# PSUM bank choice for the factor transposes of the attention merge and for the last output projection

A Trainium2 kernel in Tile, reviewed for correctness before it was run.

## The reference

~~~python
import math
import jax, jax.numpy as jnp
from jax import lax
import numpy as np
D_MODEL = 1024
BATCH = 1
SEQ = 1024
DEPTH = 2
N_MIXERS = 2
N_A_LAYERS = (DEPTH + 1) // 2
N_B_LAYERS = DEPTH // 2
CHUNK = 128
GATE_WIDTH = D_MODEL
GATE_GROUPS = 8
GATE_GROUP_DIM = GATE_WIDTH // GATE_GROUPS
WINDOW_DILATIONS = ((128, 1), (512, 4), (2048, 16))
N_DIL_GROUPS = len(WINDOW_DILATIONS)
ATT_HEADS = 8
HEAD_DIM = 64
ATT_WIDTH = ATT_HEADS * HEAD_DIM
N_BUCKETS = 32
MAX_EXACT = N_BUCKETS // 2
REL_MAX_DISTANCE = max(w for w, _ in WINDOW_DILATIONS)
D_FF = 4 * D_MODEL
EPS = 1e-6
NEG_INF = -1e30
kernel_name = "interleaved_gmlp_dilated_attention_trunk"
def _rms_norm(x, g):
    xf = x.astype(jnp.float32)
    y = xf * lax.rsqrt(jnp.mean(xf * xf, axis=-1, keepdims=True) + EPS)
    return (y * g.astype(jnp.float32)).astype(x.dtype)
def _layer_norm(x, g, b):
    xf = x.astype(jnp.float32)
    mu = jnp.mean(xf, axis=-1, keepdims=True)
    xc = xf - mu
    y = xc * lax.rsqrt(jnp.mean(xc * xc, axis=-1, keepdims=True) + EPS)
    return (y * g.astype(jnp.float32) + b.astype(jnp.float32)).astype(x.dtype)
def _t5_bucket(distance):
    small = distance < MAX_EXACT
    nf = jnp.maximum(distance, 1).astype(jnp.float32)
    large = MAX_EXACT + (jnp.log(nf / MAX_EXACT) / math.log(REL_MAX_DISTANCE / MAX_EXACT)
                         * (N_BUCKETS - MAX_EXACT)).astype(jnp.int32)
    large = jnp.minimum(large, N_BUCKETS - 1)
    return jnp.where(small, distance, large)
def _chunk_gating_mixer(h, w_in, ln_g, ln_b, w_s, b_s, w_out):
    B_, S_, _ = h.shape
    uv = jax.nn.gelu(h @ w_in, approximate=False)
    u, v = jnp.split(uv, 2, axis=-1)
    v = _layer_norm(v, ln_g, ln_b)
    nc = S_ // CHUNK
    v = v.reshape(B_, nc, CHUNK, GATE_GROUPS, GATE_GROUP_DIM)
    causal = jnp.tril(jnp.ones((CHUNK, CHUNK), dtype=bool))
    w = jnp.where(causal[None], w_s, 0.0)
    mixed = jnp.einsum('gts,bnsgc->bntgc', w, v) + b_s.T[None, None, :, :, None]
    gate = mixed.reshape(B_, S_, GATE_WIDTH)
    return (u * gate) @ w_out
def _dilated_group(q, k, v, bias_table, window, dilation):
    B_, S_, H, hd = q.shape
    blk = window // dilation
    span = blk * dilation
    Sp = -(-S_ // span) * span
    nb = Sp // span
    def split(t):
        t = jnp.pad(t, ((0, 0), (0, Sp - S_), (0, 0), (0, 0)))
        return t.reshape(B_, nb, blk, dilation, H, hd)
    def with_prev(t):
        prev = jnp.pad(t, ((0, 0), (1, 0), (0, 0), (0, 0), (0, 0), (0, 0)))[:, :-1]
        return jnp.concatenate([prev, t], axis=2)
    qb = split(q)
    kc = with_prev(split(k))
    vc = with_prev(split(v))
    s = jnp.einsum('bnqrhc,bnkrhc->bnrhqk', qb, kc) * (HEAD_DIM ** -0.5)
    rel = blk + jnp.arange(blk)[:, None] - jnp.arange(2 * blk)[None, :]
    band = (rel >= 0) & (rel <= blk)
    bucket = _t5_bucket(jnp.clip(rel, 0, blk) * dilation)
    bias = jnp.transpose(bias_table[bucket], (2, 0, 1))
    first = (jnp.arange(nb)[:, None, None] == 0) & (jnp.arange(2 * blk)[None, None, :] < blk)
    valid = band[None] & ~first
    logits = jnp.where(valid[None, :, None, None], s + bias[None, None, None], NEG_INF)
    m = jnp.max(logits, axis=-1)
    p = jnp.exp(logits - m[..., None])
    den = jnp.sum(p, axis=-1)
    num = jnp.einsum('bnrhqk,bnkrhc->bnqrhc', p, vc)
    num = num.reshape(B_, Sp, H, hd)[:, :S_]
    den = jnp.transpose(den, (0, 1, 4, 2, 3)).reshape(B_, Sp, H)[:, :S_]
    m = jnp.transpose(m, (0, 1, 4, 2, 3)).reshape(B_, Sp, H)[:, :S_]
    return num, den, m
def _dilated_attention_mixer(h, w_qkv, w_out, rel_bias):
    B_, S_, _ = h.shape
    qkv = (h @ w_qkv).astype(jnp.float32).reshape(B_, S_, 3, N_DIL_GROUPS, ATT_HEADS, HEAD_DIM)
    rb = rel_bias.astype(jnp.float32)
    nums, dens, maxs = [], [], []
    for g, (window, dil) in enumerate(WINDOW_DILATIONS):
        n_, d_, m_ = _dilated_group(qkv[:, :, 0, g], qkv[:, :, 1, g], qkv[:, :, 2, g],
                                    rb[:, g * ATT_HEADS:(g + 1) * ATT_HEADS], window, dil)
        nums.append(n_)
        dens.append(d_)
        maxs.append(m_)
    m_all = jnp.max(jnp.stack(maxs), axis=0)
    scales = [jnp.exp(m_ - m_all) for m_ in maxs]
    num_sum = sum(n_ * c[..., None] for n_, c in zip(nums, scales))
    den_sum = sum(d_ * c for d_, c in zip(dens, scales))
    o = (num_sum / den_sum[..., None]).astype(h.dtype).reshape(B_, S_, ATT_WIDTH)
    return o @ w_out
def setup_inputs(seed: int = 0) -> dict:
    key = jax.random.key(seed)
    ks = jax.random.split(key, 16)
    f32 = jnp.float32
    nrm = lambda k, shape, s: jax.random.normal(k, shape, f32) * s
    qkv_cols = 3 * N_DIL_GROUPS * ATT_HEADS * HEAD_DIM
    return {
        "x": jax.random.normal(ks[0], (BATCH, SEQ, D_MODEL), f32),
        "mix_norm_g": 1.0 + nrm(ks[1], (DEPTH, D_MODEL), 0.05),
        "mlp_norm_g": 1.0 + nrm(ks[2], (DEPTH, D_MODEL), 0.05),
        "final_norm_g": 1.0 + nrm(ks[3], (D_MODEL,), 0.05),
        "a_w_in": nrm(ks[4], (N_A_LAYERS, D_MODEL, 2 * GATE_WIDTH), D_MODEL ** -0.5),
        "a_ln_g": 1.0 + nrm(ks[5], (N_A_LAYERS, GATE_WIDTH), 0.05),
        "a_ln_b": nrm(ks[6], (N_A_LAYERS, GATE_WIDTH), 0.02),
        "a_w_s": nrm(ks[7], (N_A_LAYERS, GATE_GROUPS, CHUNK, CHUNK), CHUNK ** -0.5),
        "a_b_s": 1.0 + nrm(ks[8], (N_A_LAYERS, GATE_GROUPS, CHUNK), 0.1),
        "a_w_out": nrm(ks[9], (N_A_LAYERS, GATE_WIDTH, D_MODEL), GATE_WIDTH ** -0.5),
        "b_w_qkv": nrm(ks[10], (N_B_LAYERS, D_MODEL, qkv_cols), D_MODEL ** -0.5),
        "b_w_out": nrm(ks[11], (N_B_LAYERS, ATT_WIDTH, D_MODEL), ATT_WIDTH ** -0.5),
        "rel_bias": nrm(ks[12], (N_BUCKETS, N_DIL_GROUPS * ATT_HEADS), 0.5),
        "w_up": nrm(ks[13], (DEPTH, D_MODEL, D_FF), D_MODEL ** -0.5),
        "w_down": nrm(ks[14], (DEPTH, D_FF, D_MODEL), D_FF ** -0.5),
    }
def reference(x, mix_norm_g, mlp_norm_g, final_norm_g, a_w_in, a_ln_g, a_ln_b, a_w_s, a_b_s,
              a_w_out, b_w_qkv, b_w_out, rel_bias, w_up, w_down):
    h = x
    for layer in range(DEPTH):
        y = _rms_norm(h, mix_norm_g[layer])
        j = layer // N_MIXERS
        if layer % N_MIXERS == 0:
            y = _chunk_gating_mixer(y, a_w_in[j], a_ln_g[j], a_ln_b[j], a_w_s[j], a_b_s[j], a_w_out[j])
        else:
            y = _dilated_attention_mixer(y, b_w_qkv[j], b_w_out[j], rel_bias)
        h = h + y
        y = _rms_norm(h, mlp_norm_g[layer])
        h = h + jnp.square(jax.nn.relu(y @ w_up[layer])) @ w_down[layer]
    return _rms_norm(h, final_norm_g)
_drawn_inputs = setup_inputs
def setup_inputs(seed=0):
    import zlib
    import numpy as np
    out = dict(_drawn_inputs(seed))
    spreads = {}
    factors = {'a_ln_g': 2.7, 'a_ln_b': 6.621}
    for name, (base, spread) in spreads.items():
        noise = np.random.default_rng([zlib.crc32(name.encode()), seed]).standard_normal(out[name].shape)
        drawn = base * np.exp(spread * noise) if base else spread * noise
        out[name] = __import__('jax').numpy.asarray(drawn.astype(out[name].dtype))
    for name, factor in factors.items():
        out[name] = (out[name] * factor).astype(out[name].dtype)
    return out
~~~

## The kernel before

This version passed the check below.

Parts that the change does not touch are left out, as marked.

~~~python
from contextlib import ExitStack, nullcontext
from itertools import chain
import numpy as np
import concourse.bass as bass
import concourse.tile as tile
from concourse import mybir
from concourse._compat import with_exitstack
from concourse.masks import make_identity
F32 = mybir.dt.float32
F32R = mybir.dt.float32r
AF = mybir.ActivationFunctionType
ALU = mybir.AluOpType
PSUM = bass.MemoryType.PSUM
DRAM = bass.MemoryType.DRAM
P = 128
D = 1024
S = 1024
HALF = 512
KT = D // P
EPS = 1e-6
NEG = 1e30
BIG = 3.0e38
DIL = (1, 4, 16)
VEC = 384
# ... lines 25 to 31 left out
class Flow:
    def __init__(self):
        self.t, self.side = 0.0, []
    def add(self, gen, after=0.0):
        self.side.append([gen, (None, self.t + after)])
    def pe(self, ns):
# ... lines 38 to 71 left out
ORDER = (1, 2, 0)
COL = 0.422
TRANSPOSE = 115.0
PRIO = 60
WARM = 11
MMB = 3
OPEN = 5
WHOLE = 6
FIRST = 6
LATER = (2, 4, 6)
CALM = (1600.0, 1600.0, 1200.0, 1600.0)
PREPARED = ((1, 2, 3, 4, 5, 6), (7,))
APART = 11
BESIDE = (8, 9, 10)
STEPS = (5, 3)
ROOTS = ((0, 7, 0, 1, 0), (1, 7, 0, 1, 2))
GATE, ROWS, RB, SPREAD = 6, 10000, 5, 10000
NARROW = 68
ASIDE = {768: (4,)}
EARLY = 4
PACE = (1700.0, 1800.0, 3000.0)
LAT = dict(sum=2600.0, rms=2600.0, tile=1600.0, gate=8500.0, soft=5500.0, turn=4200.0, fe=1300.0, v=2000.0, qk=4200.0, merge=2600.0, out=700.0, fex=3.0, ve=1600.0, vd=6000.0, ex=18000.0, ones=900.0)
@with_exitstack
def trunk(ctx: ExitStack, tc: tile.TileContext, xT, w_u, w_v, w_o, w_s, b_s, w_qkv, w_vt, w_bo, rel,
# ... lines 96 to 98 left out
    const = ctx.enter_context(tc.tile_pool(name="const", bufs=1))
    slots = ctx.enter_context(tc.tile_pool(name="slots", bufs=37))
    wpool = ctx.enter_context(tc.tile_pool(name="wpool", bufs=8))
    tpool = ctx.enter_context(tc.tile_pool(name="tpool", bufs=13))
    small = ctx.enter_context(tc.tile_pool(name="small", bufs=3))
    psm = ctx.enter_context(tc.tile_pool(name="psm", bufs=MMB, space=PSUM))
    psa = ctx.enter_context(tc.tile_pool(name="psa", bufs=8 - MMB, space=PSUM))
    dram = ctx.enter_context(tc.tile_pool(name="dram", bufs=2, space=DRAM))
    ctx.enter_context(tc.manual_schedule(engines={mybir.EngineType.PE}))
    def temp():
        return tpool.tile([P, HALF], F32, tag="t", name="t")
    def spare():
        return tpool.tile([P, HALF], F32, tag="b", name="b", bufs=2)
    def rtemp():
        return tpool.tile([P, HALF], F32R, tag="t", name="tr")
    def slot(shape=(P, S), dtype=F32, name="s"):
        return slots.tile(list(shape), dtype, tag="s", name=name)
# ... lines 116 to 127 left out
    def wpair(name="wp"):
        return Pair(wpool.tile([P, 2, HALF], F32R, tag="w", name=name))
    def raw():
        return tpool.tile([P, HALF], F32, tag="r", name="r", bufs=4)
# ... lines 132 to 138 left out
    def mm_bank():
        return psm.tile([P, HALF], F32, tag="mm", name="mm")
    def at_bank():
        return psa.tile([P, HALF], F32, tag="at", name="at")
# ... lines 143 to 151 left out
    vec = const.tile([P, 7, KT], F32, name="vec")
    nc.scalar.dma_start(vec, vecs)
    ident = const.tile([P, P], F32, name="ident")
    make_identity(nc, ident)
    ones = const.tile([P, P], F32, name="ones")
    nc.vector.memset(ones, 1.0)
    scalars = small.tile([P, 2], F32, name="scalars", bufs=1)
    eps, warm = scalars[:, 0:1], scalars[:, 1:2]
    nc.vector.memset(eps, EPS)
    power = small.tile([P, 4], F32, name="power", bufs=1)
# ... lines 162 to 164 left out
    idle = psa.tile([P, HALF], F32, tag="at", name="idle")
# ... lines 166 to 170 left out
    def weight(src, own=None):
        lo = wpool.tile([P, D], F32R, tag="w", name="wlo")
        hi = wpool.tile([P, D], F32R, tag="w", name="whi")
# ... lines 174 to 186 left out
    KCOLS = [blk(k) for k in range(KT)]
    roots = []
    def rsqrt(src, scale, out=None, power_of=True):
        n = src.shape[1]
        if power_of:
            v = small.tile([P, n], F32, tag="rv", name="rv")
            nc.vector.tensor_scalar(v, src, scale, EPS, op0=ALU.mult, op1=ALU.add)
            q = small.tile([P, n], F32, tag="rq", name="rq") if out is None else out
            roots.append(nc.gpsimd.tensor_tensor(q, v, power[:, 0:n], op=ALU.pow).ins)
            return q
        sd = small.tile([P, n], F32, tag="sd", name="sd")
        nc.scalar.activation(sd, src, AF.Sqrt, bias=eps, scale=scale)
        v = small.tile([P, n], F32, tag="rv", name="rv")
        nc.vector.tensor_scalar(v, src, scale, EPS, op0=ALU.mult, op1=ALU.add)
        r = small.tile([P, n], F32, tag="rr", name="rr")
        nc.vector.reciprocal(r, sd)
        a = small.tile([P, n], F32, tag="ra", name="ra")
        nc.vector.tensor_tensor(a, r, v, op=ALU.mult)
        nc.vector.scalar_tensor_tensor(a, a, -0.5, r, op0=ALU.mult, op1=ALU.mult)
        q = small.tile([P, n], F32, tag="rq", name="rq") if out is None else out
        nc.vector.scalar_tensor_tensor(q, a, 1.5, r, op0=ALU.add, op1=ALU.mult)
        return q
    class Square:
# ... lines 210 to 235 left out
        def sums(self):
# ... lines 237 to 239 left out
            self.total()
        def rms(self, out=None, power_of=False):
            with tc.high_priority(offset=PRIO):
                return rsqrt(self.ps[:, 0:self.n // P], 1.0 / D, out, power_of)
# ... lines 244 to 272 left out
    SEVEN = (1, 5, 7, 6, 2, 3, 4)
    def three(bank, w, c, x, start, stop, own=slice(0, HALF), **kw):
        matmul(bank, w.hi[:, c], x.hi[:, own], start=start, stop=False, **kw)
        matmul(bank, w.hi[:, c], x.lo[:, own], start=False, stop=False, **kw)
        matmul(bank, w.lo[:, c], x.hi[:, own], start=False, stop=stop, **kw)
    def product(bank, w, xs, more=False):
        for k, x in enumerate(xs):
            three(bank, w, blk(k), x, not more and k == 0, k == len(xs) - 1, skip_group_check=True)
# ... lines 281 to 402 left out
    wd = {(i, p): dram.tile([P, 2, HALF], F32, name=f"wd{i}_{p}", bufs=1) for i in (*sum(PREPARED, BESIDE), APART) for p in SEVEN}
# ... lines 404 to 434 left out
    LATE = {("dl", 0, a): w_dl[0, a] for a in range(4)}
# ... lines 436 to 438 left out
    LATE_DL = {("dl", 1, a): w_dl[1, a] for a in range(4)}
    wl = {key: dram.tile([P, 2, HALF], F32, name="wl" + "_".join(map(str, key)), bufs=1) for key in (*LATE, *LATE_DL)}
# ... lines 441 to 444 left out
    def save():
        for dst, t in unsaved:
            nc.sync.dma_start(dst, t.bitcast(F32))
        unsaved.clear()
    def placed(dst, held):
        lo, r = held
        hi = rtemp()
# ... lines 452 to 509 left out
    rs = const.tile([P, 8], F32, name="rs")
# ... lines 511 to 555 left out
    def spatial():
        for n in range(8):
            yield v_done[n], 600
            v = vg[n]
            st = small.tile([P, 2, 6], F32, tag="bn", name="bn")
            for i in range(2):
                nc.vector.bn_stats(st[:, i, :], v[:, i * HALF:(i + 1) * HALF])
            mv = small.tile([P, 2], F32, tag="mv", name="mv")
# ... lines 564 to 597 left out
    for gi, chunks in enumerate(((0, 1, 2), (3, 4, 5), (6, 7))):
        banks = {}
        for k in range(KT):
# ... lines 601 to 604 left out
            if gi == 0:
                scaled(0, k)
            with tc.issue_after(roots[0] if k == 1 else gelus[5]) if gi == 1 and k else nullcontext():
                w = weight(w_v[k])
            if gi == 0:
# ... lines 610 to 615 left out
                if k == 7:
                    with tc.issue_after(begun[RB]):
                        nc.scalar.dma_start(rb.rearrange("p m t -> p (m t)"), b_s.partition_broadcast(P))
                    with tc.issue_after(gate_split[0]), tc.issue_after(gate_split[1]):
                        for i in range(3):
                            scaled(1, i, False)
            if gi == 1:
                if k == 0:
# ... lines 624 to 630 left out
            if k == 0:
                for i, n in enumerate(chunks):
                    for f in range(2):
                        banks[n, f] = mm_bank() if 2 * i + f >= 6 - MMB else at_bank()
            order = [(e, i, n, f) for i, n in enumerate(chunks) for f in range(2) for e in range(3)]
            if gi == 0 and k == 0:
                order.sort(key=lambda t: (t[0], t[3]))
            for e, i, n, f in order:
                x, c = ys[n // 4][k], blk(n % 4)
                matmul(banks[n, f], x[e == 1][:, c], w[e == 2][:, half(f)], start=(k == 0 and e == 0),
                       stop=(k == 7 and e == 2))
                if e == 2:
                    flow.pump()
                if (gi, k, i, f, e) in ROOTS:
# ... lines 645 to 647 left out
                    flow.add(spread_rms(gi), SPREAD)
                if k == 7 and e == 2 and f == 1 and (i or gi == 2):
                    v_out(banks, chunks[:i + 1])
    def u_out(m, s, ps):
# ... lines 652 to 667 left out
    for tiles in ((0, 1, 2), (3,), (4,), (5, 6, 7)):
# ... lines 669 to 671 left out
        for s in range(2):
            for i, m in enumerate(tiles):
                b = mm_bank()
                mm(b, w[i], KCOLS, ys[s])
                flow.until(lambda: gated[4 * s + 3].t is not None)
# ... lines 677 to 681 left out
    for tiles in ((0, 1), (2,), (3,), (4, 5, 6, 7)):
        w = [weight(w_o[m]) for m in tiles]
        for s in range(2):
            for i, m in enumerate(tiles):
                b = mm_bank()
                mm(b, w[i], KCOLS, us[s])
                add_h(m, half(s), b)
# ... lines 689 to 694 left out
    def hidden_tile(k, what):
        if (k, what) not in hidden:
            hidden[k, what] = dram.tile([P, HALF], F32, tag=f"hid{k}_{what}", name=f"hid{k}_{what}", bufs=1)
# ... lines 698 to 716 left out
    def mlp(layer, x, first, last, stored=None):
# ... lines 718 to 723 left out
        for s in range(2):
            banks = [at_bank() if (n < 2) == (s == 1) else mm_bank() for n in range(4)]
            if s == 0:
                banks = [mm_bank() if n < 3 else at_bank() for n in range(4)]
            order = [(j, k) for j in range(2) for k in range(4)] if s == 0 else [(j, k) for k in range(4) for j in range(2)]
            for n, (j, k) in enumerate(order):
# ... lines 730 to 734 left out
            for b, (q, i) in zip(banks, tiles):
                c[q, i, s] = temp()
                with tc.high_priority(offset=PRIO):
                    squared(c[q, i, s], b)
                if s and i and q == 0:
                    held_terms(q)
            if s == 0:
# ... lines 742 to 745 left out
        def opening(q, w, more):
            a = mm_bank()
            product(a, w[1], x.t[1])
            if q > 2:
# ... lines 750 to 752 left out
            if q == 2:
                with tc.issue_after(evacuated):
                    more()
            d = at_bank()
            product(d, w[5], x.t[5])
            if q > 2:
# ... lines 759 to 761 left out
            if q == 2:
                with tc.issue_after(evacuated):
                    t4 = x.last()
                    more()
            b = at_bank()
            product(b, w[6], x.t[6])
            if q > 2:
                more()
            nc.vector.tensor_tensor(u, u, b, op=ALU.add)
            e = at_bank()
            product(e, w[7], x.t[7])
            if q > 2:
# ... lines 774 to 797 left out
        for q in range(2, 16):
# ... lines 799 to 801 left out
            def more():
                forward()
                calls[0] += 1
                if q >= OPEN and calls[0] in LATER:
                    save()
                    next(coming_late[layer], None)
                if q == 15 and calls[0] == 7:
                    save()
            more()
            if q < OPEN:
                c11, c21, c12, c22 = opening(q, w, more)
            else:
                a = at_bank()
                product(a, w[1], x.t[1])
                more()
                sums = mm_bank()
                with tc.high_priority(offset=PRIO):
                    nc.scalar.activation(sums, a, AF.Copy)
                if down:
                    down.take(14, held, SEVEN[:4])
                d = at_bank()
                product(d, w[5], x.t[5])
                more()
                c22 = temp()
                nc.scalar.activation(c22, d, AF.Copy)
                if down:
                    down.take(14, held, SEVEN[4:])
                product(sums, w[6], x.t[6], True)
                more()
# ... lines 831 to 854 left out
            elif q == 14:
                held = hidden_terms(q, c11, c21, c12, c22, temp(), False)
            else:
                kept(q, {(0, 0): c11, (1, 0): c21, (0, 1): c12, (1, 1): c22})
# ... lines 859 to 861 left out
    class Down:
# ... lines 863 to 869 left out
        def weights(self, t, **kw):
            a, ks = self.todo[t]
            runs = []
            for k in (self.order[i] for i in ks):
                if runs and k == runs[-1][1]:
                    runs[-1][1] += 1
                else:
# ... lines 877 to 893 left out
        def run(self, w):
            for t, (a, ks) in enumerate(self.todo):
# ... lines 896 to 905 left out
                def then(evacuated, p):
                    with tc.issue_after(evacuated) if t < 3 else nullcontext():
                        more()
                        self.inputs(t + 1, (p,))
                    if self.layer == 0 and 5 <= t < 17 and p in STEPS:
                        save()
                        next(beside, None)
                if t == 16:
                    self.ends(0)
                a_ = mm_bank()
                product(a_, w[1], xs(1))
                if t < 4:
# ... lines 918 to 921 left out
                else:
                    more()
                    sums = mm_bank()
                    nc.scalar.activation(sums, a_, AF.Copy)
                    self.inputs(t + 1, (1,))
                d = at_bank()
                product(d, w[5], xs(5))
                then(add(1, 1, d), 5)
                e = at_bank()
                product(e, w[7], xs(7))
                then(add(1, 1, e), 7)
                if t == 16:
                    self.ends(1)
                b = at_bank() if t < 4 else sums
                product(b, w[6], xs(6), t >= 4)
                then(nc.vector.tensor_tensor(self.u[a], self.u[a], b, op=ALU.add).ins, 6)
# ... lines 938 to 956 left out
        def close(self, last, stored=None):
            for cols, after in last:
                s, n = cols.start // HALF, cols.stop - cols.start
                own = slice(cols.start - s * HALF, cols.stop - s * HALF)
                sq = Square(cols) if n == HALF else Square(cols, (0, 5, 6))
                for o in range(8):
                    b = mm_bank()
                    for j in range(2):
                        three(b[:, 0:n], self.we[o % 4], blk(2 * (o // 4) + j), self.xe[j, s], j == 0, j == 1, own)
# ... lines 966 to 969 left out
                    sq.add(o)
                after(sq, self.emptied)
    tab = small.tile([33, 24], F32, name="tab", bufs=1)
    nc.vector.memset(tab[32:33, :], NEG)
    nc.scalar.dma_start(tab[0:32, :], rel)
    tabs = [small.tile([33, 24], F32R, name=f"tab{e}", bufs=1) for e in range(2)]
    split(*tabs, tab)
    bvec = dram.tile([8, 3, VEC], F32, name="bvec", bufs=1)
    def bias_rows():
        for g in range(3):
# ... lines 980 to 984 left out
            yield 6000
            ps = at_bank()
            for e, t in enumerate(tabs):
                matmul(ps[0:8, 0:VEC], t[:, 8 * g:8 * g + 8], oh[0:33, 0:VEC], start=e == 0, stop=e == 1)
# ... lines 989 to 991 left out
    def value_weights(r, place=None):
        return [late("vt", k) if ("vt", k) in LATE and r == 0 else (place or wpair)().split(load(w_vt[r, k]))
                for k in range(KT)]
    flow.add(bias_rows(), 120000.0)
    firsts = []
    terms_a = Terms()
    hd = [[dram.tile([P, HALF], F32, name=f"hd{m}_{s}", bufs=1) for s in range(2)] for m in range(KT)]
# ... lines 999 to 1011 left out
                              bass.AP(tensor=bvec.tensor, offset=off, ap=[[1, P], [3 * VEC, 2], [1, 2 * P]]))
        else:
            nc.vector.memset(rev[:, 0:2 * P], NEG)
            for r in range(2):
                nc.sync.dma_start(
                    rev[64 * r:64 * r + 64, 0:2 * P].rearrange("p (a b) -> p a b", a=2)[:, :, 64 - 64 * r:128 - 64 * r],
                    bass.AP(tensor=bvec.tensor, offset=off + 64, ap=[[1, 64], [3 * VEC, 2], [1, 64]]))
        return rev, w
    def bias_turn(rev, w):
        t = spare().rearrange("p (a b) -> p a b", a=2)
        src = rev[:, 0:2 * w]
        nc.vector.tensor_copy(t[:, :, 0:w], bass.AP(tensor=src.tensor, offset=src.offset + w - 1,
                                                    ap=[list(src.ap[0]), [w, 2], [-1, w]]))
        return t
    def permuted(t, s, g):
        d = DIL[g]
        if g == 0:
            return t[:, half(s)]
        n = HALF // d
        return t.rearrange("p (r q) -> p q r", r=d)[:, s * n:(s + 1) * n, :]
    def own(t, g):
        return t if g == 0 else t.rearrange("p (q r) -> p q r", r=DIL[g])
    units = [(hp, g) for hp in range(4) for g in ORDER]
    NU = len(units)
    class Unit:
        pass
    U = []
    for hp, g in units:
        u = Unit()
        u.hp, u.g = hp, g
        u.qk, u.scored, u.v, u.pv = Event(), Event(), Event(), Event()
        U.append(u)
    merged = {(hp, i): Event() for hp in range(4) for i in range(2)}
    rested = [Event() for hp in range(4)]
    valued = {(hp, i): Event() for hp in range(4) for i in range(2)}
    vd = [dram.tile([S, 4, 4, 64], F32, name=f"vd{r}", bufs=1) for r in range(3)]
    unit_w = [{} for _ in range(NU)]
    lead, vloads = [], {}
    AHEAD = 7
    def unit_weights():
        tt = nc.vector.tensor_tensor
        for i, w in enumerate(unit_w):
            if (i, 1) in wd:
                for p in (1, 5, 6, 2, 7, 3, 4):
                    t = wpool.tile([P, 2, HALF], F32R, tag="w", name="wp")
                    lead[:] = [nc.sync.dma_start(t.bitcast(F32), wd[i, p]).ins]
                    w[p] = Pair(t)
                    yield
                continue
            n = 3 * (U[i].hp * 3 + U[i].g)
            r00, r10, r01, r11 = (load(w_qkv[n + a][:, half(b)]) for a, b in ((0, 0), (1, 0), (0, 1), (1, 1)))
            def put(p, src):
                w[p] = wpair().split(src)
            put(1, r00)
            tt(r10, r10, r11, op=ALU.add)
            tt(r00, r10, r00, op=ALU.subtract)
            yield
            put(6, r00)
            yield
            put(5, r10)
            tt(r10, r11, r00, op=ALU.subtract)
            yield
            put(2, r01)
            tt(r01, r01, r00, op=ALU.subtract)
            yield
            for p, src in ((7, r10), (3, r01), (4, r11)):
                put(p, src)
                yield
    coming = unit_weights()
    def more():
        if next(coming, 1) == 1:
            next(ending, None)
    def value_store(r, b, src):
# ... lines 1085 to 1090 left out
    VSEQ = (1, 2, 5, 6, 7, 3, 4)
    def value_operands():
        tt = nc.vector.tensor_tensor
        parts = {1: ((1, 0),), 2: ((1, 4),), 5: ((2, 0), (2, 4)), 6: ((1, 0),), 7: ((2, 4),), 3: ((1, 4),), 4: ((2, 4),)}
        order = [(p, k) for p in VSEQ for k in range(4)]
        fetched = lambda p, k: [load(w_vt[a, b + k], raw() if p == 5 and not b else temp()) for a, b in parts[p]]
        total, held = {}, [fetched(*x) for x in order[:EARLY]]
        for n, (p, k) in enumerate(order):
            r = held.pop(0)
            if n + EARLY < len(order):
                held.append(fetched(*order[n + EARLY]))
            x = r[0]
            if p == 5:
# ... lines 1104 to 1111 left out
    def all_values():
        operands, wv = value_operands(), []
        for s in range(2):
            ks = range(KT) if s == 0 else [4 * j + k for k in range(4) for j in range(2)]
            banks = [mm_bank() if s == 0 and x < 3 else at_bank() for x in range(4)]
            for n, k in enumerate(ks):
                y = terms_a.blocks[k // 4, s]
                flow.until(lambda: len(y) > k % 4)
                for b, bank in enumerate(banks):
                    x, w, c = y[k % 4], firsts[k], blk(b)
                    matmul(bank, x.hi[:, c], w.hi, start=(k == 0), stop=False)
                    matmul(bank, x.hi[:, c], w.lo, start=False, stop=False)
                    matmul(bank, x.lo[:, c], w.hi, start=False, stop=(k == KT - 1))
                    flow.pump()
                if s:
# ... lines 1127 to 1136 left out
        for n, p in enumerate(VSEQ):
            if p == 1:
                sums = banks = [at_bank() for _ in range(4)]
            elif p in (2, 5):
                others = banks = [mm_bank() if b < 3 else at_bank() for b in range(4)]
            else:
                banks = others if p == 3 else sums
# ... lines 1144 to 1148 left out
            for b, bank in enumerate(banks):
                u, k1 = uk[b][:, 0, :], uk[b][:, 1, :]
                for k in range(4):
                    flow.until(lambda: len(x) > k)
                    c, last = blk(b), k == 3
                    matmul(bank, x[k].hi[:, c], w[k].hi, start=k == 0 and opens, stop=False, skip_group_check=True)
                    matmul(bank, x[k].hi[:, c], w[k].lo, start=False, stop=False, skip_group_check=True)
                    matmul(bank, x[k].lo[:, c], w[k].hi, start=False, stop=last, skip_group_check=True)
                    flow.pump()
                if p in (1, 6):
# ... lines 1159 to 1169 left out
                if 0 < n < 6:
                    wv.append(next(operands))
                elif n == 6 and b:
                    more()
            if n == 5:
# ... lines 1175 to 1198 left out
    def unit_qk(i):
# ... lines 1200 to 1208 left out
        def place_of(m, s):
            if m not in qk:
                qk[m] = [slot((P, S), F32R, f"{'qk'[m]}{e}") for e in range(2)]
            return [permuted(t, s, g) for t in qk[m]]
        def halves(m, s, src):
            hi, lo = place_of(m, s)
            sc = -0.125 if m == 0 else 1.0
            with tc.high_priority(offset=PRIO):
                nc.scalar.activation(hi, src, AF.Copy, scale=sc)
                nc.vector.scalar_tensor_tensor(lo, src, sc, hi.bitcast(F32), op0=ALU.mult, op1=ALU.subtract)
        def total(x0, x1, t=None):
            t = temp() if t is None else t
            with tc.high_priority(offset=PRIO):
                nc.vector.tensor_tensor(t, x0, x1, op=ALU.add)
            return t
        def copied(out, src):
            with tc.high_priority(offset=PRIO):
                nc.scalar.activation(out, src, AF.Copy)
            return out
        a = mm_bank()
        product(a, w[1], x[1])
        more()
        sums = copied(mm_bank(), a)
        d = mm_bank()
        product(d, w[5], x[5])
        more()
        k1 = copied(temp(), d)
        product(sums, w[6], x[6], True)
        more()
        q1 = copied(temp(), sums)
        product(a, w[2], x[2], True)
        more()
        halves(0, 0, own(a, g))
        product(sums, w[7], x[7], True)
        more()
        if i > 0:
            flow.until(lambda: U[i - 1].scored.t is not None)
        if i < NU - 1:
            U[i + 1].bias = bias_turn(*U[i + 1].rev)
        halves(1, 1, own(total(k1, sums, k1), g))
        product(d, w[3], x[3], True)
        more()
        halves(0, 1, own(total(q1, d, q1), g))
        product(sums, w[4], x[4], True)
        more()
        halves(1, 0, own(sums, g))
        u.q, u.k = qk[0], qk[1]
        u.qk.t = flow.t
    def geometry(g, j):
        if g == 2:
            keys = [(2 * j, 1), (2 * j + 1, 1)]
        elif g == 1:
            keys = [(2 * j, 1), (2 * j, 2)]
        else:
            keys = [(2 * j - 1, 2) if j else (0, 1), (2 * j, 2)]
        at = [0, keys[0][1] * P]
        return keys, at, at[1] + keys[1][1] * P
    def scores(u, j):
        keys, at, width = geometry(u.g, j)
        sb = [at_bank(), at_bank()]
        for i in range(2):
            kc = blk(*keys[i])
            c = slice(at[i], at[i] + keys[i][1] * P)
            for a, b in ((0, 0), (0, 1), (1, 0)):
                for hd in range(2):
                    r = slice(64 * hd, 64 * hd + 64)
                    matmul(sb[hd][:, c], u.q[a][r, blk(2 * j + i)], u.k[b][r, kc],
                           start=(a == 0 and b == 0), stop=(a == 1))
        ps = []
        for hd in range(2):
            p = temp()
            for i in range(2):
                w = keys[i][1] * P
                c = slice(at[i], at[i] + w)
# ... lines 1283 to 1289 left out
        return ps
    def turned(u, j, ps, last=False):
        _, _, width = geometry(u.g, j)
        out = []
        for p in ps:
            pt = at_bank()
            for b in range(width // P):
                transpose(pt[:, blk(b)], p[:, blk(b)])
# ... lines 1298 to 1302 left out
    def values(u, j, pts):
        keys, at, _ = geometry(u.g, j)
        parts = {}
        for i in range(2):
            for x in range(keys[i][1]):
                parts.setdefault(keys[i][0] + x, []).append((at[i] + x * P, i * P))
        pv = at_bank()
        wide = [kb for kb in parts if len(parts[kb]) > 1]
        rest = [kb for kb in parts if len(parts[kb]) == 1]
# ... lines 1312 to 1315 left out
        for hd in range(2):
            for n, (kb, e) in enumerate(seq_):
# ... lines 1318 to 1320 left out
                va = u.V[tv][:, at_, 2 * hd:2 * hd + 2, :].rearrange("p a c -> p (a c)")
                matmul(pv[0:m, oc:oc + w], va[:, 0:m], pts[hd][e][:, pc:pc + w], start=(hd == 0 and n == 0),
                       stop=n == len(seq_) - 1, skip_group_check=True)
        for hd in range(2):
# ... lines 1325 to 1332 left out
    calm = [0.0]
    def turn_for(after):
        while flow.t < calm[0]:
            yield calm[0] - flow.t
        calm[0] = flow.t + after
    def scorer():
        for n, (i, j) in enumerate(seq):
            u = U[i]
            if j == 0:
                yield u.qk, LAT["qk"]
                u.st = small.tile([P, 8, 2, 2], F32, tag=f"st{u.g}", name=f"st{u.g}", bufs=2)
# ... lines 1344 to 1347 left out
            scored_at[n].t = flow.t
            if u.g == 0 and j % 2:
                flow.add(merge(u.hp, j // 2), LAT["soft"])
            if j == 3:
# ... lines 1352 to 1355 left out
    def turner():
        for n, (i, j) in enumerate(seq):
            yield scored_at[n], LAT["soft"]
            if 0 < n and i < NU - 1:
                yield valued_at[n - 1], 300
            yield from turn_for(CALM[1])
# ... lines 1362 to 1364 left out
    def valuer():
        for n, (i, j) in enumerate(seq):
# ... lines 1367 to 1376 left out
            if j == 3:
                u.pv.t = flow.t
            if u.g == 0 and j % 2:
                valued[u.hp, j // 2].t = flow.t
            yield 0
    ex = {}
    exchanged = {(hp, g): Event() for hp in range(4) for g in (1, 2)}
    def exchange(u):
        g = u.g
        sc = dram.tile([S, 4], F32, tag=f"sc{g}", name=f"sc{g}")
# ... lines 1387 to 1394 left out
        e = small.tile([P, 8, 2, 2], F32, tag=f"ex{g}", name=f"ex{g}", bufs=1)
        with tc.issue_after(lead[0]):
            nc.sync.dma_start(e.rearrange("p b a c -> p b (a c)"), sc.rearrange("(b p) v -> p b v", p=P))
        ex[u.hp, g] = e
        exchanged[u.hp, g].t = flow.t
    whole = {}
    def merge(hp, i):
        for g in (1, 2):
            yield exchanged[hp, g], 3000
        us_ = {u.g: u for u in U if u.hp == hp}
        b4 = slice(4 * i, 4 * i + 4)
        e = [(us_[0].st if g == 0 else ex[hp, g])[:, b4] for g in range(3)]
        quick = tc.high_priority(offset=PRIO)
        quick.__enter__()
        mn = small.tile([P, 4, 2], F32, tag="mn", name="mn", bufs=2)
        nc.vector.tensor_tensor(mn, e[0][:, :, :, 0], e[1][:, :, :, 0], op=ALU.min)
        nc.vector.tensor_tensor(mn, mn, e[2][:, :, :, 0], op=ALU.min)
        f = small.tile([P, 3, 4, 2], F32, tag="f", name="f", bufs=2)
        for g in range(3):
            nc.vector.tensor_tensor(f[:, g], mn, e[g][:, :, :, 0], op=ALU.subtract)
        nc.scalar.activation(f, f, AF.Exp)
        dn = small.tile([P, 4, 2], F32, tag="dn", name="dn", bufs=2)
        d2 = small.tile([P, 4, 2], F32, tag="d2", name="d2", bufs=2)
        nc.vector.tensor_tensor(dn, f[:, 0], e[0][:, :, :, 1], op=ALU.mult)
        for g in (1, 2):
            nc.vector.tensor_tensor(d2, f[:, g], e[g][:, :, :, 1], op=ALU.mult)
            nc.vector.tensor_tensor(dn, dn, d2, op=ALU.add)
        nc.vector.reciprocal(dn, dn)
        for g in range(3):
            nc.vector.tensor_tensor(f[:, g], f[:, g], dn, op=ALU.mult)
        quick.__exit__(None, None, None)
        yield LAT["merge"]
        def factors(g):
            fe = temp()
            with tc.high_priority(offset=PRIO):
                nc.scalar.activation(fe.rearrange("p (b a c) -> p b a c", b=4, a=2),
                                     f[:, g, :, :, None].to_broadcast([P, 4, 2, 64]), AF.Copy)
            return fe
        def spread_factors(fe):
            pb = at_bank()
            for b in range(4):
                transpose(pb[:, blk(b)], fe[:, blk(b)])
            return pb
        rest = None
        fe_ns = LAT["fe"] * (2.2 if hp == 3 else LAT["fex"])
        for g in (1, 2):
            fe = factors(g)
            if g == 2 and hp == 3:
                mine = factors(0)
            yield fe_ns
            if hp < 3:
                yield from turn_for(CALM[3])
            pb = spread_factors(fe)
            t = temp()
            with tc.issue_after(whole[hp, 0]) if hp == 3 and (hp, 0) in whole else nullcontext():
                nc.vector.tensor_tensor(own(t, g), permuted(us_[g].N, i, g), own(pb, g), op=ALU.mult)
            if rest is None:
                rest = t
            else:
                nc.vector.tensor_tensor(rest, rest, t, op=ALU.add)
        if i == 1:
            rested[hp].t = flow.t
        fe = mine if hp == 3 else factors(0)
        yield 0 if hp == 3 else fe_ns
        yield valued[hp, i], 1500 if hp < 3 else 0
        if hp < 3:
            yield from turn_for(CALM[3])
        N = us_[0].N[:, half(i)]
        pb = spread_factors(fe)
        with tc.high_priority(offset=PRIO):
            nc.vector.tensor_tensor(N, N, pb, op=ALU.mult)
            whole[hp, i] = nc.vector.tensor_tensor(N, N, rest, op=ALU.add).ins
        yield LAT["sum"]
        split_N(hp, i)
        merged[hp, i].t = flow.t
    outs, kept_outs = {}, {}
    def split_N(hp, i):
        N = [u for u in U if u.hp == hp and u.g == 0][0].N[:, half(i)]
        if hp < 3:
            od = dram.tile([P, 2, HALF], F32, name=f"od{hp}_{i}", bufs=1)
# ... lines 1475 to 1491 left out
            if s == 0:
                h[m] = slot(name="h")
            nc.sync.dma_start(h[m][:, half(s)], hd[m][s])
    def end_loads():
        flow.add(v_load(NU - 1))
        flow.pump()
        def behind(load, *args):
            with tc.issue_after(vloads[NU - 2]):
                load(*args)
        yield
        flow.until(lambda: NU - 2 in vloads)
        for hp in range(2):
            behind(outs_load, hp, 0)
        behind(h_load, 0, range(4))
        behind(proj_load, 0, 0)
        behind(proj_load, 1, 0)
        yield
        behind(proj_load, 2, 0)
        behind(h_load, 0, range(4, 8))
        yield
        behind(proj_load, 0, 1)
        flow.until(lambda: (2, 0) in kept_outs)
        behind(outs_load, 2, 0)
        yield
        behind(proj_load, 1, 1)
        yield
        behind(proj_load, 2, 1)
        yield
        for hp in range(2):
            behind(outs_load, hp, 1)
        behind(h_load, 1, range(8))
        yield
    ending = end_loads()
    def project(i, hps, after=None, ms=range(KT)):
        held, ms = {}, list(ms)
        def begin(m):
            held[m] = mm_bank()
            if not after:
                nc.scalar.activation(held[m], h[m][:, half(i)], AF.Copy)
        def leave(m, b):
            nc.scalar.activation(h[m][:, half(i)], b, AF.Copy)
        left = None
        begin(ms[0])
        for n, m in enumerate(ms):
            b = held.pop(m)
            for hp in hps:
                three(b, wbo[hp, m // 4], blk(m % 4), outs[hp, i], bool(after) and hp == hps[0], hp == hps[-1],
                      skip_group_check=True)
                if hp == hps[0]:
                    if left:
                        leave(*left)
                        left = None
                    if n + 1 < len(ms):
                        begin(ms[n + 1])
                flow.pump()
            if after:
                add_h(m, half(i), b)
                after(m)
            else:
                left = m, b
            yield
        if left:
            leave(*left)
    all_values()
    for gen in (scorer, turner, valuer):
        flow.add(gen())
    for i in range(NU):
        unit_qk(i)
    sq = [Square(half(s), (0, 5)) for s in range(2)]
    terms = Terms()
    while next(ending, 1) is None:
        pass
    flow.pump()
# ... lines 1565 to 1568 left out
    rest = project(1, range(3), ms=range(WHOLE))
    while (3, 0) not in outs and next(rest, 1) is None:
        pass
    flow.until(lambda: (3, 0) in outs)
# ... lines 1573 to 1595 left out
    def final(sq):
        yield from sq.sums()
        r = sq.rms(None, True)
        yield LAT["rms"]
        pb = spread(r)
        n = HALF // sq.n
        out = outT.rearrange("(k p) t -> p k t", p=P)
        aside = ASIDE.get(sq.cols.start, ())
        if aside:
            copied = temp()[:, 0:sq.n]
            nc.scalar.activation(copied, pb[:, 0:sq.n], AF.Copy)
        for k in range(0, KT, n):
            t = temp().rearrange("p (k t) -> p k t", k=n)
            for i in range(n):
# ... lines 1610 to 1613 left out
                else:
                    nc.vector.scalar_tensor_tensor(t[:, i, :], x, g, pb[:, 0:sq.n], op0=ALU.mult, op1=ALU.mult)
            nc.sync.dma_start(out[:, k:k + n, sq.cols], t)
            yield LAT["out"]
# ... lines 1618 to 1638 left out
def kernel(**inputs):
# ... lines 1640 to 1666 left out
    }
    nc = bacc.Bacc("TRN2", target_bir_lowering=False, num_devices=1, dynamic_dma_scratch_size=128)
    maps, args = {}, []
    for name, v in arrays.items():
        v = np.ascontiguousarray(v)
        maps[f"in_{name}"] = v
        args.append(nc.dram_tensor(f"in_{name}", v.shape, mybir.dt.from_np(v.dtype), kind="ExternalInput").ap())
    args.append(nc.dram_tensor("outT", (D, S), F32, kind="ExternalOutput").ap())
# ... lines 1675 to 1679 left out
~~~

## The change

The change moves some short-lived PSUM tiles from the five "at" banks to the three "mm" banks, and some the other way, so that the PE waits less for a bank. While `unit_qk` waits for the previous unit's scores, the bank of its first product `a` has already been handed to `halves`. One factor transpose of a merge may therefore borrow an "mm" bank, with `unused` marking that window and allowing one loan per window. In the last projection of the second half, odd output tiles use "at" banks so that accumulation and evacuation can overlap more deeply.

~~~diff
--- before.py
+++ after.py
@@ -1044,8 +1044,9 @@
     merged = {(hp, i): Event() for hp in range(4) for i in range(2)}
     rested = [Event() for hp in range(4)]
     valued = {(hp, i): Event() for hp in range(4) for i in range(2)}
     vd = [dram.tile([S, 4, 4, 64], F32, name=f"vd{r}", bufs=1) for r in range(3)]
+    unused = [False]
     unit_w = [{} for _ in range(NU)]
     lead, vloads = [], {}
     AHEAD = 7
     def unit_weights():
@@ -1241,9 +1242,11 @@
         halves(0, 0, own(a, g))
         product(sums, w[7], x[7], True)
         more()
         if i > 0:
+            unused[0] = True
             flow.until(lambda: U[i - 1].scored.t is not None)
+            unused[0] = False
         if i < NU - 1:
             U[i + 1].bias = bias_turn(*U[i + 1].rev)
         halves(1, 1, own(total(k1, sums, k1), g))
         product(d, w[3], x[3], True)
@@ -1430,9 +1433,10 @@
                 nc.scalar.activation(fe.rearrange("p (b a c) -> p b a c", b=4, a=2),
                                      f[:, g, :, :, None].to_broadcast([P, 4, 2, 64]), AF.Copy)
             return fe
         def spread_factors(fe):
-            pb = at_bank()
+            pb = mm_bank() if unused[0] else at_bank()
+            unused[0] = False
             for b in range(4):
                 transpose(pb[:, blk(b)], fe[:, blk(b)])
             return pb
         rest = None
@@ -1524,9 +1528,9 @@
     ending = end_loads()
     def project(i, hps, after=None, ms=range(KT)):
         held, ms = {}, list(ms)
         def begin(m):
-            held[m] = mm_bank()
+            held[m] = at_bank() if after and i and m % 2 else mm_bank()
             if not after:
                 nc.scalar.activation(held[m], h[m][:, half(i)], AF.Copy)
         def leave(m, b):
             nc.scalar.activation(h[m][:, half(i)], b, AF.Copy)
~~~

## The check

The check is the build for the chip, then a run in the instruction-level simulator with its race detector on. The run must end, and the outputs must be finite and agree with the reference within bounds. The ways it can end:

A. it passes
B. a data race: two accesses to the same memory (SBUF, PSUM or DRAM) that nothing orders, a PSUM bank conflict among them
C. a semaphore race: a wait that different increments can meet, or an increment or clear that is not ordered with a wait and can change what the wait sees
D. deadlock or hang: instructions wait on each other for ever, whether the build finds the cycle, the simulator stops, or the run times out
E. NaN or inf turns up in an output or on the way
F. wrong values: finite, but they differ from the reference by more than the check allows
G. a read of memory that was never written or still holds another tile's data, or an access out of bounds
H. the build refuses the kernel: no space, an operand or instruction that the hardware rules do not allow, or a check of the builder such as low-precision accumulation
I. the chip stops the program with an error

## The review, before the run

**Bank loan in `spread_factors` (highest risk).** At the new `unused[0] = True`, `unit_qk` has taken all three "mm" banks: `a = mm_bank()`, `copied(mm_bank(), a)` for `sums`, and `d = mm_bank()`. `sums` still awaits `w[4]` and `d` still awaits `w[3]`, both after the wait. The loan can therefore only get the bank of `a`. Clearing the flag in `spread_factors` limits this to one loan per window.

The bank of `a` is free once `halves(0, 0, own(a, g))` has read it. Those two instructions write the hi and lo tiles of q, which come from `slots` (37 tiles of 4 KB). The loan thus waits for two free SBUF slots, a dependency the "at" bank never had.

**Slot count during the units.** Part of this code is elided, so some entries are inferred.
- Activation terms: 7 products × 4 blocks, hi and lo of 512 columns each, give 28 slots.
- q and k of unit i-1 take 4. All are read until `scores(u, 3)`.
- V of one unit takes 2: eight row blocks of 4 × 64 floats.
- N takes 1 per group, so 3 during a merge, since `us_[g].N` is read until both merge halves are done.

The total is 28 + 4 + 2 + 3 = 37. With N of group 0 not yet written it is 36, which leaves one slot for two q tiles. The second q tile then waits for `scores(U[i-1], 3)` or for an N that the merge itself must release.

**PE order.** The PE is under `manual_schedule`, so code order is execution order. Work pumped inside `flow.until(lambda: U[i - 1].scored.t is not None)` before the event is set precedes `scores(U[i-1], 3)`. If a merge reaches `spread_factors` there, a cycle closes:
1. The transposes wait for the bank of `a`.
2. That bank waits for `halves(0, 0)`.
3. `halves(0, 0)` waits for a q slot.
4. The slot waits for scores that sit behind the transposes on the PE.

In the old version nothing on the PE before the end of the wait needed `a` to be evacuated.

**Does a transpose fall in the window?** `merge(hp, 0)` starts after j = 1 of group 0. It reaches its first transpose after at least about 5.5 + 2.6 + 3.9 = 12 µs, plus any wait for `exchanged[hp, g]` and `turn_for(CALM[3])`. Scores j = 3 come two turns after j = 1, roughly 9 to 12 µs. The later transposes of `merge(hp, 1)` land near the next unit's wait. Three head pairs give 18 candidates, so a hit is likely but not certain. One safe case exists: the last transpose of `merge(hp, 1)`, after `rested`, when two N slots have returned and q was first in line.

**Written bits.** The "mm" banks are also seeded: `sums = copied(mm_bank(), a)` is followed by `product(sums, w[6], x[6], True)` with no start. The Trainium skill's "PSUM — Partial Sum Buffer" page says engine writes do not set these bits and a start clears them for the whole bank. If each of the four 128-column transposes carries a start, only the last block's bits remain set. A seed placed directly in that bank would be overwritten in 384 columns. The next tenant is normally `a` of the following unit, whose start product covers all 512 columns and restores the bits. Oldest-first or rotating reuse keeps `sums` off the unrestored bank. This is a secondary risk.

**`project.begin`.** The "at" bank is used only when `after` is set. In that case the first matmul has start set and there is no `activation` seed. `add_h` evacuates each bank before many more accumulate. Safe.

**Flag lifetime.** `unused` is cleared after every wait, so head pair 3's merges after the last unit use "at" banks. Safe.

**Races and operands.** Tile orders the conflicting tile accesses here. Both pools give [P, 512] F32 tiles of one bank, so shapes and dtypes do not change. The transposes cover all 512 columns before the DVE reads `pb`. Safe.

**Least trusted:** `pb = mm_bank() if unused[0] else at_bank()`.

Chances: A 38, B 1, C 1, D 49, E 1, F 7, G 1, H 1, I 1.
Forecast: D.

## The result

The version deadlocked.

~~~text
DeadlockException: Deadlock detected!
Tile b_11706 (needed by I-11707, InstTensorCopy from kernel.py::1023) is waiting for a slot of tag 'b' (without tag= or offset=, a tile's tag is its name) of pool 'tpool' (bufs=2); all of that tag's slots are held by b_10907, b_11273.
Tile tr_11628 (needed by I-11630, InstActivation from kernel.py::169) is waiting for a slot of tag 't' of pool 'tpool' (bufs=13); all of that tag's slots are held by t_11369, t_11483, t_11488, t_11519, t_11561, t_11580, t_11585, t_11611, t_11613, tr_11544, tr_11545, tr_11552, tr_11553.
Tile q1_11618 (needed by I-11620, InstTensorScalarPtr from kernel.py::1219) is waiting for a slot of tag 's' of pool 'slots' (bufs=37); all of that tag's slots are held by N_10851, N_11194, V_11513, V_11514, k0_11276, k1_11277, q0_11154, q0_11617, q1_11155, t4_9729, t4_9741, t4_9760, t4_9779, t5_9503, t5_9516, t5_9530, t5_9544, t6_9559, t6_9591, t6_9642, t6_9681, t7_9572, t7_9616, t7_9655, t7_9710, y_9068, y_9094, y_9114, y_9140, y_9169, y_9182, y_9205, y_9215, y_9222, y_9245, y_9271, y_9297.
Tile mm_11642 (needed by I-11643, InstMatmult from kernel.py::150) is waiting for a slot of tag 'mm' (without tag= or offset=, a tile's tag is its name) of pool 'psm' (bufs=3); all of that tag's slots are held by mm_11371, mm_11433, mm_11435.
Tile wp_11787 (needed by I-11788, InstDMACopy from kernel.py::1058) is waiting for a slot of tag 'w' of pool 'wpool' (bufs=8); all of that tag's slots are held by wp_11311, wp_11365, wp_11431, wp_11517, wp_11559, wp_11615, wp_11640, wp_11768.
If the tiles on a line above must be live at the same time, raise bufs= for their tag or give some of them another tag.
  line 1679, in kernel: with tile.TileContext(nc) as tc:
~~~

## The repair

A later version passed the same check. Against the failing version:

~~~diff
--- before.py
+++ after.py
@@ -1428,19 +1428,19 @@
         quick.__exit__(None, None, None)
         yield LAT["merge"]
         def factors(g):
             fe = temp()
             with tc.high_priority(offset=PRIO):
                 nc.scalar.activation(fe.rearrange("p (b a c) -> p b a c", b=4, a=2),
                                      f[:, g, :, :, None].to_broadcast([P, 4, 2, 64]), AF.Copy)
             return fe
         def spread_factors(fe):
-            pb = mm_bank() if unused[0] else at_bank()
+            pb = at_bank()
             unused[0] = False
             for b in range(4):
                 transpose(pb[:, blk(b)], fe[:, blk(b)])
             return pb
         rest = None
         fe_ns = LAT["fe"] * (2.2 if hp == 3 else LAT["fex"])
         for g in (1, 2):
             fe = factors(g)
             if g == 2 and hp == 3:
~~~

## Why

**The fault.** The line is `pb = mm_bank() if unused[0] else at_bank()` in `spread_factors`. It makes PE work wait for a bank whose release depends on later PE work.

The placement in code order comes from `unit_qk` and the numbers, assuming they rise as the code creates tiles and instructions.

1. `a = mm_bank()`, `copied(mm_bank(), a)` and `d = mm_bank()` take the three "mm" banks. They fit the holders mm_11371, mm_11433 and mm_11435.
2. `halves(0, 0, own(a, g))` makes the pair q0_11617, q1_11618. I-11620 at line 1219 is its `scalar_tensor_tensor`, which reads `a` and writes q1_11618.
3. `unused[0] = True`, then `flow.until(lambda: U[i - 1].scored.t is not None)`. Pumped work asks for mm_11642, first used by the matmul I-11643. Among the printed lines only the loan in `spread_factors` can ask for an "mm" bank here.
4. After the wait, `bias_turn` asks for b_11706. The products by `w[3]` and `w[4]`, the last products into `d` and `sums`, come later still, with their evacuations behind them.

So the loan can only receive the bank of `a`, and only once I-11620 has run. I-11620 needs a slot for q1_11618.

**The slot count.** The 37 holders of tag "s" are 28 activation terms (12 y and 4 each of t4, t5, t6, t7), 2 N, 2 V, q0_11154, q1_11155, k0_11276, k1_11277 and q0_11617. That is 28 + 2 + 2 + 4 + 1 = 37. The hi half got the last slot; the lo half got none.

The older pairs belong to the preceding unit. The code's order of q, bias, k gives 11154/11155, b_11273, 11276/11277, then 11617/11618 and b_11706, with one bias tile per unit. Their slots return when that unit's `scores` have run. Those scores are not finished: the flag is up only while the wait lasts, and b_10907 is still held. By `U[i + 1].bias = bias_turn(*U[i + 1].rev)` each bias tile is made one unit ahead, so b_10907 is the preceding unit's bias and b_11273 the current unit's.

**The cycle.** I-11643 waits for the bank of `a`, held until I-11620 has read it. I-11620 waits for a slot. The slot waits for the previous unit's remaining scores or other readers. Under `manual_schedule` for the PE, those scores stand behind I-11643. The N tiles are no escape while the merge that reads them is stuck at its transposes; V and the terms feed later matmuls.

The waits of b_11706 and wp_11787 come later in code. They are consequences or bystanders, as tr_11628 appears to be.

**The repair.** `pb = at_bank()` removes the edge from the transposes to the bank of `a`. The PE can then reach the scores that return the slots. This is a cure, not a silencing, at the price of the loan. The assignments to `unused[0]` stay in place but nothing reads them for a decision any more. `held[m] = at_bank() if after and i and m % 2 else mm_bank()` in `project` also stays, and the repaired version passes, so that line does not cause the fault by itself.

**Not settled.** The message does not say which unit or merge half hit the window. The two N tiles fit a group-0 unit whose own N is not yet written, and also a second merge half that has already given back the N of its first group; their names carry no group. More `slots` buffers, as the tool suggests, might also break this instance; not run, and the free SBUF is not shown.

## On a chip

The build stops, so no program reaches a chip. With the same order and the same buffers it would hang there too: the Trainium skill's "TensorE: Matmul & The Clock Gate" says matmuls start and complete in program order, so the scores could not pass the waiting transposes. This rests on that page and on the cycle in the code; no chip run is shown.

## The review in hindsight

The review named the line and chose the right letter. The deciding step was to follow the borrowed bank back to its release: "The loan thus waits for two free SBUF slots, a dependency the "at" bank never had." It then counted those slots: "it is 36, which leaves one slot for two q tiles". The tool's list shows this count, with 28 terms, 4 older q and k tiles, 2 V, 2 N and one new q, and the second q tile waiting. Its four-step cycle is the one the message supports.

It kept A at 38 because it could not decide from estimated latencies whether a transpose falls inside the wait. The timing values are approximate and much of the code is left out, so that doubt was fair. The written-bits risk remained untested, since the build stopped first.

## What to carry to other kernels

Before moving a tile to a bank that looks idle, find the last reader of its present tenant and list everything that reader needs, slots in other pools included. If any of that is released only by work that stands behind the loan's own first use on an engine with a fixed order, the loan closes a cycle. Count the slots at the exact point of the loan: here 36 of 37 were in use without the new q pair, which needed two.
